# A change to a kernel

A Trainium2 kernel in Tile. Each change is traced through the code before it is run; then its result is given, and at the end why.

## The reference

~~~python
import numpy as np
def setup_inputs():
    B, N = 8, 2176
    return {
        "a": np.random.randn(B, N, N).astype(np.float32),
        "b": np.random.randn(B, N, N).astype(np.float32),
    }
def reference(a, b):
    prod = np.matmul(a, b)
    traces = np.diagonal(prod, axis1=1, axis2=2).sum(axis=-1)
    return traces.astype(np.float32)
import numpy as _np_drawn
_drawn = setup_inputs
def setup_inputs():
    _np_drawn.random.seed(228853995)
    return _drawn()
~~~

## The kernel

This version passes the check below.

~~~python
from contextlib import ExitStack
import concourse.bass as bass
import concourse.tile as tile
from concourse import mybir
from concourse._compat import with_exitstack
class Counted:
    def __init__(self, nc, name):
        self.sem, self.count = nc.alloc_semaphore(name), 0
    def by(self, ins, n=1):
        ins.then_inc(self.sem, n)
        self.count += n
        return self.count
@with_exitstack
def kernel_body(
    ctx: ExitStack,
    tc: tile.TileContext,
    a: bass.AP,
    b: bass.AP,
    out: bass.AP,
):
    nc = tc.nc
    P = 128
    BATCH, N, N2 = a.shape
    assert N == N2 and N % P == 0
    NT = N // P
    SIX, FIVE = 6, 5
    TWICE = 2 * SIX
    assert TWICE + FIVE == NT
    LAST = BATCH - 1
    bf16 = mybir.dt.bfloat16
    f32 = mybir.dt.float32
    MUL, ADD = mybir.AluOpType.mult, mybir.AluOpType.add
    SLOTS = 3
    HALF = 8 * P
    const = ctx.enter_context(tc.tile_pool(name="const", bufs=1))
    big = ctx.enter_context(tc.tile_pool(name="big", bufs=1))
    psum = ctx.enter_context(tc.tile_pool(name="psum", bufs=1, space=bass.MemoryType.PSUM))
    at = big.tile([P, NT, N], bf16, tag="at")
    a_six = big.tile([P, TWICE, N], bf16, tag="a_six")
    b_six = big.tile([P, TWICE, N], bf16, tag="b_six")
    five = big.tile([P, FIVE, N], bf16, tag="five")
    identity32 = const.tile([P, P], f32, tag="identity32")
    identity16 = const.tile([P, P], bf16, tag="identity16")
    ones = const.tile([P, 1], f32, tag="ones")
    sums = const.tile([P, 2 * LAST], f32, tag="sums")
    late = const.tile([P, 8], f32, tag="late")
    diagonal = const.tile([P, P], bf16, tag="diagonal")
    result = const.tile([P, BATCH], f32, tag="result")
    slots = [psum.tile([P, 8, P], f32, tag=f"aT{k}", name=f"aT{k}") for k in range(SLOTS)]
    trace_ps = psum.tile([P, P], f32, tag="trace")
    total = psum.tile([1, 2 * LAST + 8], f32, tag="total")
    groups = [(0, SIX), (SIX * P, SIX), (TWICE * P, FIVE)]
    def tiles_of(rows, start, m):
        words = rows.bitcast(f32)
        dst = at[:, :, start:start + P * m].rearrange("q v (p r) -> q v p r", r=m)
        pairs, singles = [], []
        for first, bm in groups:
            v = first // P
            if bm % 2 == 0:
                for t in range(bm // 2):
                    pairs.append((v + 2 * t, first // 2 + t, bm // 2))
            else:
                singles += [(v + r, first + r, bm) for r in range(bm)]
        for v, c0, step in pairs:
            yield (
                [(f32, r, words[:, r, c0:c0 + step * (P - 1) + 1:step]) for r in range(m)],
                dst[:, v:v + 2, :, :],
                lambda ps: ps[:, 0:m, :].bitcast(bf16).rearrange("q r (p s) -> q s p r", s=2),
            )
        each = 16 // m
        for at0 in range(0, len(singles), each):
            some = singles[at0:at0 + each]
            yield (
                [
                    (bf16, n * m + r, rows[:, r, c0:c0 + step * (P - 1) + 1:step])
                    for n, (_, c0, step) in enumerate(some) for r in range(m)
                ],
                dst[:, some[0][0]:some[0][0] + len(some), :, :],
                lambda ps, k=len(some): ps.bitcast(bf16).rearrange("q a b -> q (a b)")[
                    :, 0:k * m * P
                ].rearrange("q (n r p) -> q n p r", r=m, p=P),
            )
    six_tiles = [
        t for g in range(2)
        for t in tiles_of(a_six[:, g * SIX:(g + 1) * SIX, :], g * SIX * P, SIX)
    ]
    five_tiles = list(tiles_of(five, TWICE * P, FIVE))
    tiles = five_tiles + six_tiles
    EACH, HEAD = len(tiles), len(five_tiles)
    SECOND = HEAD + len(six_tiles) // 2
    on_vector = [n for n in range(EACH) if n % 4 == 3]
    on_scalar = [n for n in range(EACH) if n % 4 != 3]
    def flat(t):
        return t.rearrange("p r k -> p (r k)")
    def six(src):
        return src[0:TWICE * P, :].rearrange("(g p r) k -> p g (r k)", g=2, r=SIX)
    def rows_of(src, start, m, r0, r1):
        return src[start:start + P * m, :].rearrange("(p r) k -> p (r k)", r=m)[:, r0 * N:r1 * N]
    by_twos = "p (g r) k -> p g (r k)"
    def last_b(v):
        if v < TWICE:
            return b_six[:, v, :]
        return five[:, v - TWICE, :]
    class Piece:
        def __init__(self, v0, v1, lo=0, hi=N, parts=((0, P),)):
            self.v0, self.v1, self.lo, self.hi, self.parts = v0, v1, lo, hi, parts
            t, base = (b_six, 0) if v0 < TWICE else (five, TWICE)
            start, m = next((s, m) for s, m in groups if s <= v0 * P < s + m * P)
            r0, r1 = v0 - start // P, v1 - start // P
            assert r1 <= m and (v1 - v0 == 1 or (lo, hi) == (0, N))
            self.dst = flat(t[:, v0 - base:v1 - base, :])[:, lo:hi + (v1 - v0 - 1) * N]
            src = b[LAST, start:start + P * m, :].rearrange("(p r) k -> p (r k)", r=m)
            self.src = src[:, r0 * N + lo:(r1 - 1) * N + hi]
    pieces = [
        Piece(0, 3), Piece(3, 6), Piece(6, 9), Piece(9, 12), Piece(12, 14),
        Piece(14, 15, parts=((0, 8), (8, 120), (120, P))), Piece(15, 16),
        Piece(16, 17, 4 * P, N), Piece(16, 17, P, 4 * P), Piece(16, 17, 0, P),
    ]
    shares = [
        (0, N, 0), (0, N, 0), (0, N, 0), (0, N, 0), (0, 0, 6), (0, N, 0), (HALF, N, 2),
        (4 * P, 8 * P, 0), (0, 0, 0), (0, 0, 0),
    ]
    words, middle = flat(b_six[:, 0:2, :].bitcast(f32)), N // 2
    nc.scalar.dma_start(out=words, in_=rows_of(a[0], TWICE * P, FIVE, 0, 1))
    nc.scalar.copy(out=five[:, 0, :middle], in_=words[:, :middle])
    nc.vector.tensor_copy(out=five[:, 0, middle:], in_=words[:, middle:])
    with tc.tile_critical(no_gpsimd_drain=True) as section:
        def counted(name):
            return Counted(nc, name)
        d_a6, d_a5, d_b6, d_b5 = (counted(f"load_{x}") for x in ("a6", "a5", "b6", "b5"))
        d_half = [counted(f"half{g}") for g in range(2)]
        d_late = [counted(f"late{n}") for n in range(len(pieces))]
        zeros, ready = counted("zeros"), counted("ready")
        moved, made = nc.alloc_semaphore("moved"), nc.alloc_semaphore("made")
        free = [nc.alloc_semaphore(f"free{k}") for k in range(SLOTS)]
        scalar_done, vector_done = counted("scalar_done"), counted("vector_done")
        product, early, added = counted("product"), counted("early"), counted("added")
        parts, summed, resulted = counted("parts"), counted("summed"), counted("resulted")
        stored, idle = counted("stored"), nc.alloc_semaphore("idle")
        gp = nc.gpsimd
        arrivals = []
        def fetch(count, dst, src, opens=0):
            reached = count.by(gp.dma_start(out=dst, in_=src), 16)
            if opens:
                arrivals.append((count.sem, reached, opens))
        for n in range(BATCH):
            if n == 0:
                fetch(d_a5, flat(five[:, 1:FIVE, :]), rows_of(a[0], TWICE * P, FIVE, 1, FIVE), 1)
            else:
                gp.wait_ge(product.sem, 2 * n - 1)
                fetch(d_a5, flat(five), rows_of(a[n], TWICE * P, FIVE, 0, FIVE), 1)
                gp.wait_ge(made, EACH * n)
            if n < LAST:
                fetch(d_a6, a_six.rearrange(by_twos, g=2), six(a[n]), 2)
            else:
                for g in range(2):
                    fetch(
                        d_half[g], flat(a_six[:, g * SIX:(g + 1) * SIX, :]),
                        rows_of(a[n], g * SIX * P, SIX, 0, SIX), 1,
                    )
            if n == 0:
                tc.wait_critical_data_deps()
                gp.wait_ge(zeros.sem, 2)
                for t in (identity32, identity16):
                    ready.by(gp.affine_select(
                        out=t, in_=t, compare_op=mybir.AluOpType.not_equal, fill=1.0, base=0,
                        pattern=[[-1, P]], channel_multiplier=1,
                    ))
            if n < LAST:
                gp.wait_ge(made, EACH * n + HEAD)
                fetch(d_b5, flat(five), rows_of(b[n], TWICE * P, FIVE, 0, FIVE))
                if n:
                    gp.wait_ge(product.sem, 2 * n)
                fetch(d_b6, b_six.rearrange(by_twos, g=2), six(b[n]))
                continue
            gp.wait_ge(product.sem, 2 * n)
            for k, piece in enumerate(pieces):
                if piece.v0 == TWICE:
                    gp.wait_ge(made, EACH * n + HEAD)
                for p0, p1 in piece.parts:
                    fetch(d_late[k], piece.dst[p0:p1], piece.src[p0:p1])
        for _ in range(20):
            gp.sem_inc(idle)
        gp.drain()
        sp = nc.sync
        for sem, reached, opens in arrivals:
            sp.wait_ge(sem, reached)
            sp.sem_inc(moved, opens)
        pe = nc.tensor
        pe.wait_ge(ready.sem, 3)
        for k in range(SLOTS):
            pe.sem_inc(free[k])
        with pe.Fori(0, BATCH):
            for n, (moves, _, _) in enumerate(tiles):
                if n in (0, HEAD, SECOND):
                    pe.wait_ge(moved, 1).then_inc(moved, -1)
                ps = slots[n % SLOTS]
                pe.wait_ge(free[n % SLOTS], 1).then_inc(free[n % SLOTS], -1)
                for dtype, place, src in moves:
                    if dtype == f32:
                        last = pe.transpose(ps[:, place, :], src, identity32)
                    else:
                        ps16 = ps.bitcast(bf16).rearrange("q a b -> q (a b)")
                        last = pe.transpose(ps16[:, place * P:(place + 1) * P], src, identity16)
                last.then_inc(made, 1)
        pe.wait_ge(product.sem, 2 * LAST)
        early.by(pe.matmul(total[:, 0:2 * LAST], ones, sums, start=True, stop=True))
        pe.wait_ge(scalar_done.sem, BATCH)
        pe.wait_ge(vector_done.sem, BATCH)
        work = []
        for k, (piece, (lo, hi, more)) in enumerate(zip(pieces, shares)):
            mine = []
            for v in range(piece.v0, piece.v1):
                row = last_b(v)
                for c in range(piece.lo, piece.hi, P):
                    if not lo <= c < hi:
                        mine.append((k, at[:, v, c:c + P], row[:, c:c + P]))
            work += mine
            if more:
                x = at[:, piece.v1 - 1, :]
                work += [(k, x[:, 0:P], x[:, 0:4 * P])] * more
        waited, real = -1, [w for w in work if w[2].shape[-1] == P]
        for w in work:
            k, x, y = w
            if k != waited:
                pe.wait_ge(d_late[k].sem, d_late[k].count)
                waited = k
            if y.shape[-1] == P:
                ins = pe.matmul(trace_ps, x, y, start=w is real[0], stop=w is real[-1])
            else:
                pe.matmul(slots[0][:, 0:4, :], x, y, start=True, stop=True)
        added.by(ins)
        act = nc.scalar
        for n in range(BATCH):
            for t in on_scalar:
                _, dst, view = tiles[t]
                if t == on_scalar[0] and n:
                    act.wait_ge(product.sem, 2 * n)
                act.wait_ge(made, EACH * n + t + 1)
                ins = act.copy(out=dst, in_=view(slots[t % SLOTS]))
                if t != on_scalar[-1]:
                    ins.then_inc(free[t % SLOTS], 1)
                else:
                    scalar_done.by(ins)
        dve = nc.vector
        ready.by(dve.memset(ones, 1.0))
        for t in (identity32, identity16):
            zeros.by(dve.memset(t, 0.0))
        def multiply_reduce(x, y, acc, out=None):
            return dve.tensor_tensor_reduce(
                out=x if out is None else out, in0=x, in1=y, scale=1.0, scalar=0.0,
                op0=MUL, op1=ADD, accum_out=acc,
            )
        for n in range(BATCH):
            for t in on_vector:
                _, dst, view = tiles[t]
                if t == on_vector[0] and n:
                    dve.wait_ge(product.sem, 2 * n)
                dve.wait_ge(made, EACH * n + t + 1)
                ins = dve.tensor_copy(out=dst, in_=view(slots[t % SLOTS]))
                if t != on_vector[-1]:
                    ins.then_inc(free[t % SLOTS], 1)
                else:
                    vector_done.by(ins)
            dve.wait_ge(vector_done.sem, n + 1).then_inc(free[on_vector[-1] % SLOTS], 1)
            dve.wait_ge(scalar_done.sem, n + 1).then_inc(free[on_scalar[-1] % SLOTS], 1)
            if n == LAST:
                continue
            for k, (load, t, v0) in enumerate(((d_b5, five, TWICE), (d_b6, b_six, 0))):
                dve.wait_ge(load.sem, 16 * (n + 1))
                product.by(multiply_reduce(
                    flat(at[:, v0:v0 + t.shape[1], :]), flat(t), sums[:, 2 * n + k:2 * n + k + 1],
                ))
        dve.wait_ge(early.sem, 1)
        dve.reduce_sum(
            out=result[:1, 0:LAST],
            in_=total[:, 0:2 * LAST].rearrange("o (b n) -> o b n", n=2),
            axis=mybir.AxisListType.X,
        )
        cols = 0
        for k, (piece, (lo, hi, _)) in enumerate(zip(pieces, shares)):
            if hi > lo:
                dve.wait_ge(d_late[k].sem, d_late[k].count)
                t, base = (b_six, 0) if piece.v0 < TWICE else (five, TWICE)
                if piece.v1 - piece.v0 > 1:
                    x = flat(at[:, piece.v0:piece.v1, :])
                    y = flat(t[:, piece.v0 - base:piece.v1 - base, :])
                else:
                    x, y = at[:, piece.v0, lo:hi], last_b(piece.v0)[:, lo:hi]
                parts.by(multiply_reduce(x, y, late[:, cols:cols + 1]))
                cols += 1
        dve.wait_ge(added.sem, 1)
        parts.by(multiply_reduce(identity32, trace_ps, late[:, cols:cols + 1], out=diagonal))
        cols += 1
        pe.wait_ge(parts.sem, cols)
        summed.by(pe.matmul(
            total[:, 2 * LAST:2 * LAST + cols], ones, late[:, :cols], start=True, stop=True,
        ))
        dve.wait_ge(summed.sem, 1)
        resulted.by(dve.reduce_sum(
            out=result[:1, LAST:], in_=total[:, 2 * LAST:2 * LAST + cols],
            axis=mybir.AxisListType.X,
        ))
        sp.wait_ge(resulted.sem, 1)
        stored.by(sp.dma_start(
            out=out.rearrange("(a b) -> a b", a=1), in_=result[:1, :],
        ), 16)
    landed = gp.to_reg(16)
    awaited = gp.wait_ge(stored.sem, landed).then_inc(stored.sem, 1)
    tc.add_manual_dep(
        awaited.ins, section.name,
        mybir.DependencyInfo(mybir.DependencyClass.NoSync, mybir.DependencyReason.DATA),
    )
_INS = ['a', 'b']
_OUTS = [((8,), 'float32')]
def kernel(**inputs):
    import numpy as _np
    import concourse.bacc as _bacc
    import concourse.tile as _tile
    from concourse import mybir as _mybir
    from concourse.bass_utils import run_bass_kernel_spmd as _run
    nc = _bacc.Bacc("TRN2", target_bir_lowering=False, num_devices=1)
    arrays, args = {}, []
    for name in _INS:
        a = _np.ascontiguousarray(inputs[name])
        if a.dtype.kind in "iu":
            a = a.astype(_np.int64)
        arrays[f"in_{name}_dram"] = a
        args.append(nc.dram_tensor(f"in_{name}_dram", a.shape, _mybir.dt.from_np(a.dtype), kind="ExternalInput").ap())
    for i, (shape, dtype) in enumerate(_OUTS):
        dt = _mybir.dt.from_np(_np.dtype(dtype))
        args.append(nc.dram_tensor(f"out_{i}_dram", shape, dt, kind="ExternalOutput").ap())
    with _tile.TileContext(nc) as tc:
        kernel_body(tc, *args)
    r = _run(nc, [arrays], core_ids=[0])
    got = tuple(r.results[0][f"out_{i}_dram"] for i in range(len(_OUTS)))
    return got[0]
~~~

## The check

Each version is built for the chip and then run in the instruction-level simulator with its race detector on. The run must end, and the outputs must be finite and agree with the reference within bounds. A version can fail by a data race, a semaphore race, a deadlock, NaN or inf, wrong values, a read of memory that it has not written, or a refusal by the build. The simulator fills memory that was never written with NaN and refuses most reads of bytes that still belong to an earlier tile. Tile gives a tile its slot at its first write; tiles of one tag take their slots in the order in which the code first writes them, while other ready work may be reordered; a deadlock over slots is found when the kernel is built.

## Change 1, to the kernel above

~~~diff
--- before.py
+++ after.py
@@ -43,12 +43,12 @@
     identity16 = const.tile([P, P], bf16, tag="identity16")
     ones = const.tile([P, 1], f32, tag="ones")
     sums = const.tile([P, 2 * LAST], f32, tag="sums")
-    late = const.tile([P, 8], f32, tag="late")
+    late = const.tile([P, 10], f32, tag="late")
     diagonal = const.tile([P, P], bf16, tag="diagonal")
     result = const.tile([P, BATCH], f32, tag="result")
     slots = [psum.tile([P, 8, P], f32, tag=f"aT{k}", name=f"aT{k}") for k in range(SLOTS)]
     trace_ps = psum.tile([P, P], f32, tag="trace")
-    total = psum.tile([1, 2 * LAST + 8], f32, tag="total")
+    total = psum.tile([1, 2 * LAST + 10], f32, tag="total")
     groups = [(0, SIX), (SIX * P, SIX), (TWICE * P, FIVE)]
     def tiles_of(rows, start, m):
         words = rows.bitcast(f32)
@@ -112,14 +112,13 @@
             src = b[LAST, start:start + P * m, :].rearrange("(p r) k -> p (r k)", r=m)
             self.src = src[:, r0 * N + lo:(r1 - 1) * N + hi]
     pieces = [
-        Piece(0, 3), Piece(3, 6), Piece(6, 9), Piece(9, 12), Piece(12, 14),
-        Piece(14, 15, parts=((0, 8), (8, 120), (120, P))), Piece(15, 16),
+        Piece(0, 3), Piece(3, 6), Piece(6, 8), Piece(8, 10), Piece(10, 12), Piece(12, 14),
+        Piece(14, 15), Piece(15, 16),
         Piece(16, 17, 4 * P, N), Piece(16, 17, P, 4 * P), Piece(16, 17, 0, P),
     ]
-    shares = [
-        (0, N, 0), (0, N, 0), (0, N, 0), (0, N, 0), (0, 0, 6), (0, N, 0), (HALF, N, 2),
-        (4 * P, 8 * P, 0), (0, 0, 0), (0, 0, 0),
-    ]
+    all_rows = [(p.v0, p.v1, 0, N) for p in pieces]
+    shares = all_rows[:5] + [(12, 13, 0, N), all_rows[6], (15, 16, HALF, N), (16, 17, 4 * P, 8 * P), None, None]
+    WARM = 5
     words, middle = flat(b_six[:, 0:2, :].bitcast(f32)), N // 2
     nc.scalar.dma_start(out=words, in_=rows_of(a[0], TWICE * P, FIVE, 0, 1))
     nc.scalar.copy(out=five[:, 0, :middle], in_=words[:, :middle])
@@ -187,10 +186,7 @@
             sp.wait_ge(sem, reached)
             sp.sem_inc(moved, opens)
         pe = nc.tensor
-        pe.wait_ge(ready.sem, 3)
-        for k in range(SLOTS):
-            pe.sem_inc(free[k])
-        with pe.Fori(0, BATCH):
+        def transposes():
             for n, (moves, _, _) in enumerate(tiles):
                 if n in (0, HEAD, SECOND):
                     pe.wait_ge(moved, 1).then_inc(moved, -1)
@@ -203,33 +199,34 @@
                         ps16 = ps.bitcast(bf16).rearrange("q a b -> q (a b)")
                         last = pe.transpose(ps16[:, place * P:(place + 1) * P], src, identity16)
                 last.then_inc(made, 1)
-        pe.wait_ge(product.sem, 2 * LAST)
-        early.by(pe.matmul(total[:, 0:2 * LAST], ones, sums, start=True, stop=True))
+        with pe.Fori(0, 2) as turn:
+            with pe.If(turn):
+                pe.wait_ge(ready.sem, 3)
+                for k in range(SLOTS):
+                    pe.sem_inc(free[k])
+                with pe.Fori(0, BATCH):
+                    transposes()
         pe.wait_ge(scalar_done.sem, BATCH)
         pe.wait_ge(vector_done.sem, BATCH)
         work = []
-        for k, (piece, (lo, hi, more)) in enumerate(zip(pieces, shares)):
-            mine = []
+        for k, (piece, share) in enumerate(zip(pieces, shares)):
+            v0, v1, lo, hi = share or (0, 0, 0, 0)
             for v in range(piece.v0, piece.v1):
-                row = last_b(v)
                 for c in range(piece.lo, piece.hi, P):
-                    if not lo <= c < hi:
-                        mine.append((k, at[:, v, c:c + P], row[:, c:c + P]))
-            work += mine
-            if more:
-                x = at[:, piece.v1 - 1, :]
-                work += [(k, x[:, 0:P], x[:, 0:4 * P])] * more
-        waited, real = -1, [w for w in work if w[2].shape[-1] == P]
-        for w in work:
-            k, x, y = w
+                    if not (v0 <= v < v1 and lo <= c < hi):
+                        work.append((k, at[:, v, c:c + P], last_b(v)[:, c:c + P]))
+        waited = -1
+        for n, (k, x, y) in enumerate(work):
             if k != waited:
+                if waited == WARM:
+                    held = at[:, pieces[WARM].v1 - 1, 0:8 * P].bitcast(f32)
+                    pe.matmul(slots[0][:, 0:4, :], identity32, held, start=True, stop=True)
                 pe.wait_ge(d_late[k].sem, d_late[k].count)
                 waited = k
-            if y.shape[-1] == P:
-                ins = pe.matmul(trace_ps, x, y, start=w is real[0], stop=w is real[-1])
-            else:
-                pe.matmul(slots[0][:, 0:4, :], x, y, start=True, stop=True)
+            ins = pe.matmul(trace_ps, x, y, start=n == 0, stop=n == len(work) - 1)
         added.by(ins)
+        pe.wait_ge(product.sem, 2 * LAST)
+        early.by(pe.matmul(total[:, 0:2 * LAST], ones, sums, start=True, stop=True))
         act = nc.scalar
         for n in range(BATCH):
             for t in on_scalar:
@@ -271,27 +268,28 @@
                 product.by(multiply_reduce(
                     flat(at[:, v0:v0 + t.shape[1], :]), flat(t), sums[:, 2 * n + k:2 * n + k + 1],
                 ))
+        cols = 0
+        for k, share in enumerate(shares):
+            if share:
+                v0, v1, lo, hi = share
+                dve.wait_ge(d_late[k].sem, d_late[k].count)
+                t, base = (b_six, 0) if v0 < TWICE else (five, TWICE)
+                if v1 - v0 > 1:
+                    x = flat(at[:, v0:v1, :])
+                    y = flat(t[:, v0 - base:v1 - base, :])
+                else:
+                    x, y = at[:, v0, lo:hi], last_b(v0)[:, lo:hi]
+                parts.by(multiply_reduce(x, y, late[:, cols:cols + 1]))
+                cols += 1
+        dve.wait_ge(added.sem, 1)
+        parts.by(multiply_reduce(identity32, trace_ps, late[:, cols:cols + 1], out=diagonal))
+        cols += 1
         dve.wait_ge(early.sem, 1)
         dve.reduce_sum(
             out=result[:1, 0:LAST],
             in_=total[:, 0:2 * LAST].rearrange("o (b n) -> o b n", n=2),
             axis=mybir.AxisListType.X,
         )
-        cols = 0
-        for k, (piece, (lo, hi, _)) in enumerate(zip(pieces, shares)):
-            if hi > lo:
-                dve.wait_ge(d_late[k].sem, d_late[k].count)
-                t, base = (b_six, 0) if piece.v0 < TWICE else (five, TWICE)
-                if piece.v1 - piece.v0 > 1:
-                    x = flat(at[:, piece.v0:piece.v1, :])
-                    y = flat(t[:, piece.v0 - base:piece.v1 - base, :])
-                else:
-                    x, y = at[:, piece.v0, lo:hi], last_b(piece.v0)[:, lo:hi]
-                parts.by(multiply_reduce(x, y, late[:, cols:cols + 1]))
-                cols += 1
-        dve.wait_ge(added.sem, 1)
-        parts.by(multiply_reduce(identity32, trace_ps, late[:, cols:cols + 1], out=diagonal))
-        cols += 1
         pe.wait_ge(parts.sem, cols)
         summed.by(pe.matmul(
             total[:, 2 * LAST:2 * LAST + cols], ones, late[:, :cols], start=True, stop=True,
~~~

### Trace

1. The hunks, in order.
- Hunk 1: `late` grows from 8 to 10 columns and `total` from 22 to 24 fp32 columns.
- Hunk 2: 11 `pieces` replace 10, with no split `parts`. `shares` become `(v0, v1, lo, hi)` or `None`, and `WARM = 5` is added. This touches the `d_late` list, `b_six`, `five` and `at`.
- Hunk 3: the transposes become the function `transposes()`.
- Hunk 4: the `ready` wait, the `free` increments and the batch loop move under `Fori(0, 2)` and `If(turn)`. `work` is rebuilt, one fp32 matmul into `slots[0]` replaces the filler matmuls, and the `product` wait and `early` matmul move behind `added`.
- Hunk 5: the `early` wait and the first `reduce_sum` over `total` move behind all the `parts` instructions on VectorE.

2. Constants. N = 2176, NT = 17, LAST = 7. A six-row group yields 6 pair tiles and, with `each = 16 // 6 = 2` over 5 singles, 3 more, so 9 per group and 18 in all. The five-row group yields 6 + 2 = 8. So HEAD = 8, SECOND = 17, EACH = 26. PSUM holds three slots of 4 KiB (6 banks), `trace_ps` (1 bank) and `total`, now 96 bytes and still one bank. That is 8 banks, as before.

3. Do the pieces build and load? `Piece(6, 8)`, `(8, 10)` and `(10, 12)` lie in the group at row 768, with r1 = 2, 4, 6 ≤ 6. `Piece(12, 14)` has r0 = 0, r1 = 2 ≤ 5. Each piece is one DMA, so every `d_late[k].count` is 16. The guard `if piece.v0 == TWICE: gp.wait_ge(made, EACH * n + HEAD)` fires at piece 5 with 26·7 + 8 = 190. Pieces 6 to 10 are issued behind that wait, so `five` is overwritten only after its transposes.

4. Is every product covered once? `shares` has 5 + 6 = 11 entries.
- Pieces 0 to 4 (rows 0 to 11): VectorE alone.
- Piece 5: row 12 on VectorE, row 13 on TensorE in 17 chunks.
- Piece 6: row 14 on VectorE.
- Piece 7: row 15, columns 1024 to 2175 on VectorE, 8 chunks below 1024 on TensorE.
- Piece 8: row 16, columns 512 to 1023 on VectorE, 9 chunks from 1024 on TensorE.
- Pieces 9 and 10: 3 and 1 chunks on TensorE.

`work` has 38 entries, with `start` on the first and `stop` on the last. Nine shares plus the diagonal give `cols = 10`, which fills `late` and `total[:, 14:24]` exactly. VectorE writes in place into `at` (`out=x`), but only into rows and columns that TensorE does not read.

5. The new control flow. `turn` takes 0 and 1, and as printed the body runs on one trip only. `ready` is then awaited at 3, each `free[k]` is raised once, and `made` reaches 8·26 = 208, the same counts as before. How the builder lowers `pe.If(turn)` around a nested `Fori` is not printed, and the Trainium skill does not say. The verdict does not rest on it.

6. The wait `pe.wait_ge(product.sem, 2 * LAST)` no longer precedes `work`. Can TensorE read `at` while batch 6's in-place product still writes it? `pe.wait_ge(scalar_done.sem, BATCH)` stays. ScalarE reaches count 8 only after `act.wait_ge(product.sem, 2 * n)` at n = 7, which is 14. `vector_done` at 8 covers VectorE's copies. The loads are covered by `pe.wait_ge(d_late[k].sem, ...)` for k = 5, 7, 8, 9, 10. These waits close the question.

7. The warm matmul. `waited` goes −1, 5, and at k = 7 the test `waited == WARM` holds once. `held = at[:, 13, 0:1024].bitcast(f32)` is [128, 512] fp32, and the output `slots[0][:, 0:4, :]` is 512 fp32, one bank. Row 13 was written by the batch 7 copies, and no share writes it afterwards. Each word's upper half is a finite bf16, so the word is finite. The readers of `slots[0]` finished before `scalar_done` and `vector_done` reached 8. Its `start=True` clears bits in its own bank, so the open group in `trace_ps` keeps accumulating from k = 7 on.

8. The moved `early` matmul. It follows `added.by(ins)` and `pe.wait_ge(product.sem, 14)`, reads `sums[:, 0:14]` and writes `total[:, 0:14]`. At the same time VectorE may read `trace_ps` after `dve.wait_ge(added.sem, 1)`, which is another bank. Is there a cycle? `early` needs only `product` = 14 and the loads. VectorE's shares need `d_late`, and `parts` reaches 10 without `early`. Every wait can be met.

9. The bank of `total` at the end. The VectorE stream is now:
- `parts.by(multiply_reduce(identity32, trace_ps, ...))`, raising `parts` to 10
- `dve.wait_ge(early.sem, 1)`
- `dve.reduce_sum(... in_=total[:, 0:2 * LAST] ...)`, with no increment
- `dve.wait_ge(summed.sem, 1)`

The TensorE stream is the `early` matmul, then `pe.wait_ge(parts.sem, cols)` with cols = 10, then the `summed` matmul writing `total[:, 14:24]`.

Does anything order that write against the read of `total[:, 0:14]`? The only wait in front of the matmul is `parts ≥ 10`, and the tenth increment now comes from the instruction before the `reduce_sum`. In the earlier version the `reduce_sum` stood ahead of all the `parts` instructions. Now the same event releases both accesses: `early` needs nothing from VectorE beyond `product`, so it can already be 1. The `summed` wait comes after the read and does not hold it back. All of this sits inside `tile_critical`, where the printed semaphores are the ordering.

Both accesses lie on partition 0 of one bank. The Trainium skill, "PSUM — Partial Sum Buffer", states that a TensorE write and a VectorE read on one bank and quadrant collide even at disjoint columns, and that the guard must go by bank and not by address. The pair is an unordered bank conflict.

10. Remaining places. The `start=True` of `summed` clears bits and not data, so columns 0 to 13 keep their sums. `late[:, :10]` is fully written once `parts` is 10. The store waits on `resulted`, raised by the second `reduce_sum`. The first `reduce_sum`, into `result[:1, 0:7]`, carries no increment of its own and is separated from the second by the `summed` wait, which makes it a lesser doubt that comes later than step 9.

11. Weighing. Coverage, counts, space and the warm matmul close on printed lines. The lowering of `If` is an unseen builder matter and not a shown fault. The missing order in step 9 is present in the program on every schedule, since no semaphore links the read of `total[:, 0:14]` with the write of `total[:, 14:24]`. The forecast is that the race detector stops the run there with a PSUM bank conflict between VectorE and TensorE on `total`.

Verdict before the run: it fails with a data race (chance of passing: 17 in 100).

### Result

The version failed with a data race.

~~~text
PsumBankConflict: PSUM bank conflict (core 0): PE WRITE(total_79) and the earlier DVE READ(total_79) both use PSUM bank 7, partitions 0-31, and nothing orders them: the earlier instruction is DVE instruction #101 and engine PE is only synchronized with DVE instructions through #100.
Prior Instruction I-1003 : DVE TensorReduce wait:S[early]>=1 out=[dt.float32@result_74_set:[[8, 1], [1, 7]]] in=[dt.float32@total_79_set:[[24, 1], [2, 7], [1, 2]]] op=AluOpType.add axis=AxisListType.X 
Current Instruction I-1005 :  PE Matmult wait:S[parts]>=10 out=[dt.float32@total_79_set+14:[[24, 1], [1, 10]]] in=[dt.float32@late_72_set:[[10, 128], [1, 10]], dt.float32@ones_70_set:[[1, 128], [1, 1]]] start_tensor_calc=True stop_tensor_calc=True tile_size=(128, 32) tile_position=(0, 0)  update:S[summed]++1
~~~

## Trying a fix

Step 9 found it: #101 is the `reduce_sum` on `total`, #100 the diagonal raising `parts` to 10, and I-1005 the `summed` matmul. PE must wait for #101's completion; giving it an eleventh increment keeps the change's order, and `result` also gains an explicit guard.

~~~diff
--- before.py
+++ after.py
@@ -286,10 +286,10 @@
         cols += 1
         dve.wait_ge(early.sem, 1)
-        dve.reduce_sum(
+        parts.by(dve.reduce_sum(
             out=result[:1, 0:LAST],
             in_=total[:, 0:2 * LAST].rearrange("o (b n) -> o b n", n=2),
             axis=mybir.AxisListType.X,
-        )
-        pe.wait_ge(parts.sem, cols)
+        ))
+        pe.wait_ge(parts.sem, parts.count)
         summed.by(pe.matmul(
             total[:, 2 * LAST:2 * LAST + cols], ones, late[:, :cols], start=True, stop=True,
~~~

The printed count is 10 multiply-reduces plus the `reduce_sum`, so `parts.count` is 11 where the PE wait is written, while `cols` stays 10 for the slices. No cycle arises: `early` needs only `product` at 14 and work already queued, and the `reduce_sum` needs only `early`. Only the final matmul, reduction and store remain after the reported conflict, so a hidden second fault is possible but unlikely; coverage of the products was recounted as complete. Chance of passing: 92 in 100.

The patched version passed the check.

The printed lines give `parts.count` = 11, and the run ends and finds no second fault; the patched version was not run on a chip. This cures the fault, giving up only the unsafe overlap of read and matmul. "PE must wait" is too strong: all eight banks are allocated, but one of the two matmuls could write to a bank of `slots` that is no longer in use. With one bank kept, the read placed ahead of `dve.wait_ge(added.sem, 1)` would serve without an eleventh increment, since the wait for ten would then cover it. "Only the final matmul, reduction and store remain" omits the closing `gp.wait_ge(stored.sem, landed)`.

## Why change 1 failed

The deciding rule is in the Trainium skill, "PSUM — Partial Sum Buffer": two engines on one bank and quadrant collide even at disjoint columns. Before the change the read stood ahead of every `parts` instruction, so the wait on `parts` covered it. A chip would be harmed whenever the two overlap (not run): that page reports status 1004 and wrong elements in most colliding reads, a smaller share of them for a small read such as this one.

The trace in hindsight. Step 9 decided it and holds. Steps 8 and 9 understate what `early` needs: its matmul also stands behind `pe.wait_ge(scalar_done.sem, BATCH)` and `pe.wait_ge(vector_done.sem, BATCH)`, the second raised by VectorE. Those counts are reached before any `parts` instruction, so neither the absence of a cycle nor the missing order changes.

The result settles part of step 5's doubt: the patched version keeps `pe.If(turn)` around the nested `Fori`, so it builds and runs in the simulator; its lowering stays unprinted. The lesser doubt of step 10, the first `reduce_sum` into `result[:1, 0:7]`, is closed in the patched version: its own increment is awaited before the `summed` matmul, and the second `reduce_sum` and the store follow from there.

To carry over. When one engine's read or write of PSUM is moved within a hand-synchronized section, check whether it now falls after the increment that releases another engine's access to the same bank and quadrant. Disjoint columns of one tile do not separate the two.
